# Pacing of the projection fillers across the attention phases: shares counted per unit and carried over phase boundaries, with phase 0 retuned

A Trainium2 kernel in Tile, reviewed for correctness before it was run.

## The reference

~~~python
import math
import jax, jax.numpy as jnp
from jax import lax
import numpy as np
D_MODEL = 1024
BATCH = 1
SEQ = 1024
DEPTH = 1
HEAD_DIM = 64
DIFF_HEADS = 4
DIFF_WIDTH = DIFF_HEADS * 2 * HEAD_DIM
NSA_HEADS = 8
NSA_KV_HEADS = 2
NSA_GROUP = NSA_HEADS // NSA_KV_HEADS
NSA_WIDTH = NSA_HEADS * HEAD_DIM
NSA_KV_WIDTH = NSA_KV_HEADS * HEAD_DIM
CMP_BLOCK = 32
CMP_STRIDE = 16
CMP_HIDDEN = 128
SEL_BLOCK = 64
SEL_TOPN = 16
WINDOW = 512
N_GATES = 3 * NSA_HEADS
Q_BLOCK = 128
SEL_Q_BLOCK = 32
MIX_WIDTH = DIFF_WIDTH + NSA_WIDTH
D_FF = -(-8 * D_MODEL // (3 * 256)) * 256
N_ALIBI = DIFF_HEADS + NSA_HEADS
LN_EPS = 1e-5
RMS_EPS = 1e-5
NEG_INF = -1e30
DEEPNORM_ALPHA = (2.0 * DEPTH) ** 0.25
DEEPNORM_BETA = (8.0 * DEPTH) ** -0.25
OFF_DQ = 0
OFF_DK = OFF_DQ + DIFF_WIDTH
OFF_DV = OFF_DK + DIFF_WIDTH
OFF_NQ = OFF_DV + DIFF_WIDTH
OFF_CK = OFF_NQ + NSA_WIDTH
OFF_CV = OFF_CK + NSA_KV_WIDTH
OFF_SK = OFF_CV + NSA_KV_WIDTH
OFF_SV = OFF_SK + NSA_KV_WIDTH
OFF_WK = OFF_SV + NSA_KV_WIDTH
OFF_WV = OFF_WK + NSA_KV_WIDTH
OFF_G = OFF_WV + NSA_KV_WIDTH
N_IN = OFF_G + N_GATES
kernel_name = "hybrid_diffattn_nsa_alibi_deepnorm"
def lambda_init(layer_idx):
    return 0.8 - 0.6 * math.exp(-0.3 * layer_idx)
def alibi_slopes():
    return jnp.asarray(2.0 ** (-8.0 * (np.arange(N_ALIBI) + 1) / N_ALIBI), dtype=jnp.float32)
def layer_norm(x, g, b):
    xf = x.astype(jnp.float32)
    mu = xf.mean(-1, keepdims=True)
    var = jnp.square(xf - mu).mean(-1, keepdims=True)
    return ((xf - mu) * lax.rsqrt(var + LN_EPS) * g.astype(jnp.float32) + b.astype(jnp.float32)).astype(x.dtype)
def rms_norm(x, g):
    xf = x.astype(jnp.float32)
    return (xf * lax.rsqrt(jnp.mean(xf * xf, -1, keepdims=True) + RMS_EPS) * g.astype(jnp.float32)).astype(x.dtype)
def masked_softmax(s, mask):
    s = jnp.where(mask, s.astype(jnp.float32), NEG_INF)
    return jax.nn.softmax(s, axis=-1) * mask
def diff_attention(q, k, v, lq1, lk1, lq2, lk2, subln_g, slopes, lam_init):
    B, T = q.shape[0], q.shape[1]
    dt = v.dtype
    f32 = jnp.float32
    lam = (jnp.exp(jnp.sum(lq1.astype(f32) * lk1.astype(f32)))
           - jnp.exp(jnp.sum(lq2.astype(f32) * lk2.astype(f32))) + lam_init)
    scale = HEAD_DIM ** -0.5
    nq = T // Q_BLOCK
    qb = q.reshape(B, nq, Q_BLOCK, DIFF_HEADS, 2, HEAD_DIM).swapaxes(0, 1)
    kpos = jnp.arange(T)
    def block(args):
        qi, q_blk = args
        qpos = qi * Q_BLOCK + jnp.arange(Q_BLOCK)
        dist = (qpos[:, None] - kpos[None, :]).astype(f32)
        s = jnp.einsum('bqhcd,bkhcd->bhcqk', q_blk, k).astype(f32) * scale
        s = s - slopes[None, :, None, None, None] * dist
        p = masked_softmax(s, dist >= 0)
        a = p[:, :, 0] - lam * p[:, :, 1]
        return jnp.einsum('bhqk,bkhe->bqhe', a.astype(dt), v)
    o = lax.map(block, (jnp.arange(nq), qb))
    o = o.swapaxes(0, 1).reshape(B, T, DIFF_HEADS, 2 * HEAD_DIM)
    o = (rms_norm(o, subln_g).astype(jnp.float32) * (1.0 - lam_init)).astype(dt)
    return o.reshape(B, T, DIFF_WIDTH)
def compress_kv(kv, pe, w1, w2):
    B, T = kv.shape[0], kv.shape[1]
    n_cmp = (T - CMP_BLOCK) // CMP_STRIDE + 1
    idx = jnp.arange(n_cmp)[:, None] * CMP_STRIDE + jnp.arange(CMP_BLOCK)[None, :]
    blk = kv[:, idx] + pe[None, None, :, None, :]
    blk = jnp.moveaxis(blk, 3, 2).reshape(B, n_cmp, NSA_KV_HEADS, CMP_BLOCK * HEAD_DIM)
    return jax.nn.gelu(blk @ w1) @ w2
def nsa_attention(q, ck, cv, sk, sv, wk, wv, gates, pe_k, w1_k, w2_k, pe_v, w1_v, w2_v, slopes):
    B, T = q.shape[0], q.shape[1]
    dt = q.dtype
    f32 = jnp.float32
    G, Hg = NSA_KV_HEADS, NSA_GROUP
    scale = HEAD_DIM ** -0.5
    t = jnp.arange(T)
    kc = compress_kv(ck, pe_k, w1_k, w2_k)
    vc = compress_kv(cv, pe_v, w1_v, w2_v)
    n_cmp = kc.shape[1]
    cmp_start = jnp.arange(n_cmp) * CMP_STRIDE
    mask_c = (cmp_start + CMP_BLOCK - 1)[None, :] <= t[:, None]
    s_c = jnp.einsum('btghd,bngd->btghn', q, kc) * scale
    p_cmp = masked_softmax(s_c, mask_c[None, :, None, None, :])
    o_cmp = jnp.einsum('btghn,bngd->btghd', p_cmp.astype(dt), vc)
    n_sel = T // SEL_BLOCK
    sel_start = jnp.arange(n_sel) * SEL_BLOCK
    overlap = ((cmp_start[:, None] <= sel_start[None, :] + SEL_BLOCK - 1)
               & (cmp_start[:, None] + CMP_BLOCK - 1 >= sel_start[None, :])).astype(f32)
    imp = jnp.einsum('btghn,ns->btgs', p_cmp, overlap)
    cur = t // SEL_BLOCK
    blk = jnp.arange(n_sel)
    forced = (blk[None, :] == 0) | (blk[None, :] == cur[:, None]) | (blk[None, :] == cur[:, None] - 1)
    future = blk[None, :] > cur[:, None]
    imp = jnp.where(forced[None, :, None, :], jnp.inf,
                    jnp.where(future[None, :, None, :], -jnp.inf, imp))
    top_n = min(SEL_TOPN, n_sel)
    _, sel_idx = lax.top_k(imp, top_n)
    ks_blk = sk.reshape(B, n_sel, SEL_BLOCK, G, HEAD_DIM).transpose(0, 3, 1, 2, 4)
    vs_blk = sv.reshape(B, n_sel, SEL_BLOCK, G, HEAD_DIM).transpose(0, 3, 1, 2, 4)
    nqc = T // SEL_Q_BLOCK
    qc = q.reshape(B, nqc, SEL_Q_BLOCK, G, Hg, HEAD_DIM).swapaxes(0, 1)
    ic = sel_idx.reshape(B, nqc, SEL_Q_BLOCK, G, top_n).swapaxes(0, 1)
    b_ix = jnp.arange(B)[:, None, None, None]
    g_ix = jnp.arange(G)[None, None, :, None]
    n_keys = top_n * SEL_BLOCK
    def sel_block(args):
        ci, q_blk, i_blk = args
        kg = ks_blk[b_ix, g_ix, i_blk].reshape(B, SEL_Q_BLOCK, G, n_keys, HEAD_DIM)
        vg = vs_blk[b_ix, g_ix, i_blk].reshape(B, SEL_Q_BLOCK, G, n_keys, HEAD_DIM)
        qpos = ci * SEL_Q_BLOCK + jnp.arange(SEL_Q_BLOCK)
        kpos = (i_blk[..., None] * SEL_BLOCK + jnp.arange(SEL_BLOCK)).reshape(B, SEL_Q_BLOCK, G, n_keys)
        dist = (qpos[None, :, None, None] - kpos).astype(f32)
        s = jnp.einsum('bqghd,bqgkd->bqghk', q_blk, kg).astype(f32) * scale
        s = s - slopes[None, None, :, :, None] * dist[:, :, :, None, :]
        p = masked_softmax(s, (dist >= 0)[:, :, :, None, :])
        return jnp.einsum('bqghk,bqgkd->bqghd', p.astype(dt), vg)
    o_sel = lax.map(sel_block, (jnp.arange(nqc), qc, ic))
    o_sel = o_sel.swapaxes(0, 1).reshape(B, T, G, Hg, HEAD_DIM)
    kwp = jnp.pad(wk, ((0, 0), (WINDOW, 0), (0, 0), (0, 0)))
    vwp = jnp.pad(wv, ((0, 0), (WINDOW, 0), (0, 0), (0, 0)))
    nq = T // Q_BLOCK
    qb = q.reshape(B, nq, Q_BLOCK, G, Hg, HEAD_DIM).swapaxes(0, 1)
    span = WINDOW + Q_BLOCK
    def win_block(args):
        qi, q_blk = args
        start = qi * Q_BLOCK
        kblk = lax.dynamic_slice_in_dim(kwp, start, span, axis=1)
        vblk = lax.dynamic_slice_in_dim(vwp, start, span, axis=1)
        qpos = start + jnp.arange(Q_BLOCK)
        kpos = start - WINDOW + jnp.arange(span)
        dist_i = qpos[:, None] - kpos[None, :]
        mask = (dist_i >= 0) & (dist_i < WINDOW) & (kpos >= 0)[None, :]
        dist = dist_i.astype(f32)
        s = jnp.einsum('bqghd,bkgd->bqghk', q_blk, kblk).astype(f32) * scale
        s = s - slopes[None, None, :, :, None] * dist[None, :, None, None, :]
        p = masked_softmax(s, mask[None, :, None, None, :])
        return jnp.einsum('bqghk,bkgd->bqghd', p.astype(dt), vblk)
    o_win = lax.map(win_block, (jnp.arange(nq), qb))
    o_win = o_win.swapaxes(0, 1).reshape(B, T, G, Hg, HEAD_DIM)
    o = gates[..., 0:1] * o_cmp + gates[..., 1:2] * o_sel + gates[..., 2:3] * o_win
    return o.reshape(B, T, NSA_WIDTH)
def setup_inputs(seed: int = 0) -> dict:
    key = jax.random.key(seed)
    ks = jax.random.split(key, 24)
    f32 = jnp.float32
    nrm = lambda k, shape, s: jax.random.normal(k, shape, f32) * s
    L = DEPTH
    col_scale = np.ones((N_IN,), np.float32)
    col_scale[OFF_DV:OFF_DV + DIFF_WIDTH] = DEEPNORM_BETA
    for off in (OFF_CV, OFF_SV, OFF_WV):
        col_scale[off:off + NSA_KV_WIDTH] = DEEPNORM_BETA
    w_in = nrm(ks[1], (L, D_MODEL, N_IN), D_MODEL ** -0.5) * jnp.asarray(col_scale)
    return {
        "x": nrm(ks[0], (BATCH, SEQ, D_MODEL), 1.0),
        "w_in": w_in,
        "diff_lq1": nrm(ks[2], (L, HEAD_DIM), 0.1),
        "diff_lk1": nrm(ks[3], (L, HEAD_DIM), 0.1),
        "diff_lq2": nrm(ks[4], (L, HEAD_DIM), 0.1),
        "diff_lk2": nrm(ks[5], (L, HEAD_DIM), 0.1),
        "diff_subln_g": 1.0 + nrm(ks[6], (L, 2 * HEAD_DIM), 0.02),
        "cmp_pe_k": nrm(ks[7], (L, CMP_BLOCK, HEAD_DIM), 0.02),
        "cmp_w1_k": nrm(ks[8], (L, CMP_BLOCK * HEAD_DIM, CMP_HIDDEN), (CMP_BLOCK * HEAD_DIM) ** -0.5),
        "cmp_w2_k": nrm(ks[9], (L, CMP_HIDDEN, HEAD_DIM), CMP_HIDDEN ** -0.5),
        "cmp_pe_v": nrm(ks[10], (L, CMP_BLOCK, HEAD_DIM), 0.02),
        "cmp_w1_v": nrm(ks[11], (L, CMP_BLOCK * HEAD_DIM, CMP_HIDDEN), (CMP_BLOCK * HEAD_DIM) ** -0.5),
        "cmp_w2_v": nrm(ks[12], (L, CMP_HIDDEN, HEAD_DIM), CMP_HIDDEN ** -0.5),
        "w_out": nrm(ks[13], (L, MIX_WIDTH, D_MODEL), MIX_WIDTH ** -0.5 * DEEPNORM_BETA),
        "ln1_g": 1.0 + nrm(ks[14], (L, D_MODEL), 0.02),
        "ln1_b": nrm(ks[15], (L, D_MODEL), 0.02),
        "w_gate": nrm(ks[16], (L, D_MODEL, D_FF), D_MODEL ** -0.5),
        "w_up": nrm(ks[17], (L, D_MODEL, D_FF), D_MODEL ** -0.5),
        "w_down": nrm(ks[18], (L, D_FF, D_MODEL), D_FF ** -0.5 * DEEPNORM_BETA),
        "ln2_g": 1.0 + nrm(ks[19], (L, D_MODEL), 0.02),
        "ln2_b": nrm(ks[20], (L, D_MODEL), 0.02),
    }
def reference(x, w_in, diff_lq1, diff_lk1, diff_lq2, diff_lk2, diff_subln_g,
              cmp_pe_k, cmp_w1_k, cmp_w2_k, cmp_pe_v, cmp_w1_v, cmp_w2_v,
              w_out, ln1_g, ln1_b, w_gate, w_up, w_down, ln2_g, ln2_b):
    B, T, _ = x.shape
    slopes = alibi_slopes()
    diff_slopes = slopes[:DIFF_HEADS]
    nsa_slopes = slopes[DIFF_HEADS:].reshape(NSA_KV_HEADS, NSA_GROUP)
    for l in range(DEPTH):
        h = x @ w_in[l]
        dq = h[..., OFF_DQ:OFF_DK].reshape(B, T, DIFF_HEADS, 2, HEAD_DIM)
        dk = h[..., OFF_DK:OFF_DV].reshape(B, T, DIFF_HEADS, 2, HEAD_DIM)
        dv = h[..., OFF_DV:OFF_NQ].reshape(B, T, DIFF_HEADS, 2 * HEAD_DIM)
        nq = h[..., OFF_NQ:OFF_CK].reshape(B, T, NSA_KV_HEADS, NSA_GROUP, HEAD_DIM)
        kv = lambda o: h[..., o:o + NSA_KV_WIDTH].reshape(B, T, NSA_KV_HEADS, HEAD_DIM)
        gates = jax.nn.sigmoid(h[..., OFF_G:N_IN].reshape(B, T, NSA_KV_HEADS, NSA_GROUP, 3))
        o_diff = diff_attention(dq, dk, dv, diff_lq1[l], diff_lk1[l], diff_lq2[l], diff_lk2[l],
                                diff_subln_g[l], diff_slopes, lambda_init(l))
        o_nsa = nsa_attention(nq, kv(OFF_CK), kv(OFF_CV), kv(OFF_SK), kv(OFF_SV), kv(OFF_WK), kv(OFF_WV),
                              gates, cmp_pe_k[l], cmp_w1_k[l], cmp_w2_k[l],
                              cmp_pe_v[l], cmp_w1_v[l], cmp_w2_v[l], nsa_slopes)
        mix = jnp.concatenate([o_diff, o_nsa], axis=-1) @ w_out[l]
        x = layer_norm(DEEPNORM_ALPHA * x + mix, ln1_g[l], ln1_b[l])
        ffn = (jax.nn.silu(x @ w_gate[l]) * (x @ w_up[l])) @ w_down[l]
        x = layer_norm(DEEPNORM_ALPHA * x + ffn, ln2_g[l], ln2_b[l])
    return x
_drawn_inputs = setup_inputs
def setup_inputs(seed=0):
    import zlib
    import numpy as np
    out = dict(_drawn_inputs(seed))
    spreads = {}
    factors = {'diff_lk2': 5.802,
     'diff_subln_g': 8.0,
     'cmp_pe_k': 8.0,
     'cmp_w1_k': 6.856,
     'cmp_w2_k': 6.579,
     'cmp_pe_v': 8.0,
     'cmp_w1_v': 2.935,
     'ln1_g': 2.759,
     'ln1_b': 2.766,
     'ln2_g': 2.836,
     'ln2_b': 2.95}
    for name, (base, spread) in spreads.items():
        noise = np.random.default_rng([zlib.crc32(name.encode()), seed]).standard_normal(out[name].shape)
        drawn = base * np.exp(spread * noise) if base else spread * noise
        out[name] = __import__('jax').numpy.asarray(drawn.astype(out[name].dtype))
    for name, factor in factors.items():
        out[name] = (out[name] * factor).astype(out[name].dtype)
    return out
~~~

## The kernel before

This version passed the check below.

Parts that the change does not touch are left out, as marked.

~~~python
import math
from contextlib import ExitStack
import numpy as np
import concourse.bass as bass
import concourse.tile as tile
from concourse import mybir
from concourse.masks import make_identity
from concourse._compat import with_exitstack
F32 = mybir.dt.float32
F32R = mybir.dt.float32r
AF = mybir.ActivationFunctionType
ALU = mybir.AluOpType
AX = mybir.AxisListType
P = 128
T = 1024
DM = 1024
NB = T // P
KT = DM // P
DFF = 2816
NF = DFF // P
NCMP = 63
NC = NCMP + 1
WIN_BLOCKS = 5
FILL_LATER = 2000
BIG = 1.0e30
ALPHA = float(np.float32(2.0 ** 0.25))
LAM_INIT = 0.8 - 0.6 * math.exp(-0.3 * 0)
SLOPES = [float(v) for v in (2.0 ** (-8.0 * (np.arange(12) + 1) / 12)).astype(np.float32)]
EPS = 1e-5
@with_exitstack
def layer_kernel(ctx: ExitStack, tc: tile.TileContext, xT, x, w_t, w_vg, w_dv, lam_in, subln,
                 pe, w1, w2, w_out, ln1, w_gate, w_up, w_down, ln2, out):
    nc = tc.nc
    const = ctx.enter_context(tc.tile_pool(name="const", bufs=1))
    big = ctx.enter_context(tc.tile_pool(name="big", bufs=8))
    slots = ctx.enter_context(tc.tile_pool(name="slots", bufs=1))
    psum = ctx.enter_context(tc.tile_pool(name="psum", bufs=1, space=bass.MemoryType.PSUM))
    dram = ctx.enter_context(tc.tile_pool(name="dram", bufs=1, space=bass.MemoryType.DRAM))
    def ps_s():
        return psum.tile([P, 512], F32, tag="S", name="psS", bufs=2)
    def ps_t():
        return psum.tile([P, 512], F32, tag="T", name="psT", bufs=3)
    def ps_o():
        return psum.tile([P, 512], F32, tag="O", name="psO", bufs=1)
    def ps_m():
        return psum.tile([P, 512], F32, tag="M", name="psM", bufs=2)
    def slot(n, dt=F32R, wide=False):
        w = 1024 + NC if n in (0, 6) else 1024
        t = slots.tile([P, w], dt, tag=f"slot{n}", name=f"slot{n}", bufs=1)
        return t if wide or w == 1024 else t[:, :1024]
    def w_tile(dt=F32R):
        return slots.tile([P, 1024], dt, tag="w", name="w", bufs=5)
    mix_d = dram.tile([NB, P, KT, P], F32, name="mix_d")
    wo_d = dram.tile([2, 4, P, 1024], F32, name="wo_d")
    x1_d = dram.tile([NB, P, DM], F32, name="x1_d")
    a_d = dram.tile([NF // 2, 7, P, 512], F32, name="a_d")
    t_d = dram.tile([NF // 2, 7, P, 512], F32, name="t_d")
    def split(src, hi, lo, l_eng="dve"):
        nc.scalar.copy(hi, src)
        eng = nc.vector if l_eng == "dve" else nc.gpsimd
        eng.tensor_sub(lo, src, hi.bitcast(F32))
    def load_split(src, hi, lo, n=1024, l_eng="dve", land=None, pieces=1):
        raw = land or w_tile(F32)
        for k in range(pieces):
# ... lines 65 to 67 left out
        return hi, lo
    def load_split_here(src, hi, lo, l_eng="dve", order=(0,)):
        n = 1024 // len(order)
        for k in order:
# ... lines 72 to 78 left out
    def big_tile(dt=F32R):
        return big.tile([P, 2, 1024], dt, tag="big", name="big")
# ... lines 81 to 87 left out
    ident = const.tile([P, P], F32, name="ident")
    make_identity(nc, ident)
    mhalf = const.tile([P, 8], F32, name="mhalf")
# ... lines 91 to 102 left out
    with ExitStack() as ctx_a:
        pa = ctx_a.enter_context(tc.tile_pool(name="pa", bufs=1))
        def small(shape, tag, bufs, dt=F32):
            return pa.tile(shape, dt, tag=tag, name=tag, bufs=bufs)
        def proj_rows(parts, n, i, ps, mm3=mm3):
            for wh, wl, k0, nk in parts:
                for kk in range(nk):
                    k = k0 + kk
# ... lines 111 to 131 left out
        w2s = const.tile([P, 2, 64], F32, name="w2s")
        pes = const.tile([P, 2, 16], F32, name="pes")
        vcc = [const.tile([P, P], F32R, name=f"vcc{g}") for g in range(2)]
        def compress(c, A):
# ... lines 136 to 145 left out
            for jh in range(2):
                w = t_tile(F32) if c else slot(4 + jh, F32)
                nc.sync.dma_start(w, w1[:, c, jh, :])
                w1s.append(w)
            hp = ps_m()
            for jh in range(2):
                for j in range(8):
                    nc.tensor.matmul(hp[:, :P], lhsT=w1s[jh][:, j * P:(j + 1) * P],
                                     rhs=blk[jh][:, j * P:(j + 1) * P],
                                     start=(jh == 0 and j == 0), stop=(jh == 1 and j == 7))
            xg = small([P, P], "tmp", 3)
            sg = small([P, P], "ms", 2)
# ... lines 158 to 191 left out
        dsel = pa.tile([P, 1024], F32, tag="dsel", name="dsel", bufs=1)
        dwin = pa.tile([P, 640], F32, tag="dwin", name="dwin", bufs=1)
        dcmp = pa.tile([P, NC + 56], F32, tag="dcmp", name="dcmp", bufs=1)
        qscale = pa.tile([P, 12], F32, tag="qscale", name="qscale", bufs=1)
        valid = pa.tile([P, 8], F32, tag="valid", name="valid", bufs=1)
        lam = pa.tile([P, 4], F32, tag="lam", name="lam", bufs=1)
        g08 = pa.tile([P, 1], F32, tag="g08", name="g08", bufs=1)
        gates = pa.tile([P, 8, 24], F32, tag="gates", name="gates", bufs=1)
        def masks():
            nc.gpsimd.iota(dsel, pattern=[[-1, 1024]], base=896, channel_multiplier=1,
                           allow_small_or_imprecise_dtypes=True)
            nc.gpsimd.affine_select(dsel, dsel, pattern=[[-1, 1024]], base=896, channel_multiplier=1,
                                    compare_op=ALU.is_ge, fill=BIG)
            nc.gpsimd.iota(dwin, pattern=[[-1, 640]], base=512, channel_multiplier=1,
                           allow_small_or_imprecise_dtypes=True)
            nc.gpsimd.affine_select(dwin, dwin, pattern=[[-1, 640]], base=512, channel_multiplier=1,
                                    compare_op=ALU.is_ge, fill=BIG)
            nc.gpsimd.affine_select(dwin, dwin, pattern=[[1, 640]], base=-1, channel_multiplier=-1,
                                    compare_op=ALU.is_ge, fill=BIG)
            nc.gpsimd.memset(dcmp, 0.0)
            nc.gpsimd.affine_select(dcmp, dcmp, pattern=[[-16, NC + 56]], base=865, channel_multiplier=1,
                                    compare_op=ALU.is_ge, fill=BIG)
            for n in range(12):
# ... lines 215 to 217 left out
            nc.gpsimd.memset(valid, 1.0)
            nc.gpsimd.affine_select(valid, valid, pattern=[[128, 8]], base=-31, channel_multiplier=1,
                                    compare_op=ALU.is_ge, fill=0.0)
            lv = small([P, 256], "tmp", 3).rearrange("p (n d) -> p n d", n=4)
# ... lines 222 to 235 left out
        def streamed(cols, n=1):
            return n * max(0.105, cols / 2400 + 0.0125)
        def row_ops(cols, n):
            return n * 0.24 + 0.00104 * cols
# ... lines 240 to 247 left out
        def scores(q, k, k0, width, dist, slope, m, t, cmp=None):
            c = NC if cmp else 0
            n = (c + width + 511) // 512
            w = -(-(c + width) // (32 * n)) * 32
            part, at = width - (n - 1) * w, 0
            m0 = None
            for h in range(n):
                ps = ps_s()
                ks = slice(k0 + at, k0 + at + part + c)
                mm = nc.tensor.matmul(ps[:, :c + part], lhsT=q[0], rhs=k[:, ks], start=True, stop=False)
                if h == 0:
                    marks.append(mm.ins)
                nc.tensor.matmul(ps[:, :c + part], lhsT=q[1], rhs=k[:, ks], start=False, stop=True)
                if c:
                    k0 += c
                    nc.vector.tensor_tensor_reduce(out=cmp[0], in0=ps[:, :c], in1=cmp[1], scale=slope, scalar=3.0e38,
                                                   op0=ALU.add, op1=ALU.min, accum_out=cmp[2])
                m1 = m if h == n - 1 else pa.tile([P, 1], F32, tag="m0", name="m0", bufs=4)
                nc.vector.tensor_tensor_reduce(out=t[:, at:at + part], in0=ps[:, c:c + part],
                                               in1=dist[:, at:at + part], scale=slope,
                                               scalar=3.0e38 if h == 0 else m0, op0=ALU.add, op1=ALU.min,
                                               accum_out=m1)
                at, part, c, m0 = at + part, w, 0, m1
        def t_tiles(width):
            if width <= 512:
                t = pa.tile([P, 1024], F32, tag="t", name="t", bufs=6)
                return [t[:, 0:512], t[:, 512:1024]]
            return [pa.tile([P, 1024], F32, tag="t", name="t", bufs=6) for _ in range(2)]
        def exps(t, width, m, r):
            nc.scalar.activation(t[:, :width], t[:, :width], AF.Exp, bias=m, scale=-1.0, accum_out=r)
        def pt_tile(dt=F32R):
            return pa.tile([P, 1024], dt, tag="pt", name="pt", bufs=3)
# ... lines 280 to 299 left out
        def nsa_units(p, qt, K, V):
# ... lines 301 to 304 left out
            def make(i, kind):
# ... lines 306 to 309 left out
                def front():
# ... lines 311 to 314 left out
                    if kind == 0:
                        pc = pa.tile([P, 2, NC], F32, tag="pc", name="pc", bufs=3)
                        ts.append(pc)
                    for a in range(2):
                        ms, rs = ([t[:, n:n + 1] for n in (a, 2 + a)] for t in (m, r))
# ... lines 320 to 326 left out
                    for a in range(2):
                        for n, t in ((1 + kind, ts[a][:, :width]), (0, pc[:, a, :] if kind == 0 else None)):
                            if t is not None:
                                gc = heads[a] * 3 + n
                                c = a if n else 2 + a
                                nc.gpsimd.tensor_scalar(t, t, r[:, c:c + 1], gates[:, i, gc:gc + 1],
                                                        op0=ALU.mult, op1=ALU.mult)
                def back(fill):
                    if kind == 0:
                        state["po"] = po = ps_o()
# ... lines 337 to 339 left out
                    for jj in range(0, nb, 2):
                        js = range(jj, min(jj + 2, nb))
                        pt = transposed([ts[a][:, j * P:(j + 1) * P] for j in js for a in range(2)])
                        for n, j in enumerate(js):
                            v = V[kind][:, (j0 + j) * P:(j0 + j + 1) * P]
                            last = kind == 1 and j == nb - 1
                            nc.tensor.matmul(po[:, :256], lhsT=v, rhs=pt[:, 0, n * 256:(n + 1) * 256],
                                             start=False, stop=False)
# ... lines 348 to 357 left out
                n = -(-cols // 512)
                pe = n * streamed(cols / n, 4) + streamed(P, 2 * nb + 2 * (1 - kind)) + streamed(256, 2 * nb + 1 - kind)
                dve = 2 * row_ops(width, n) + nb // 2 * 0.69 + nb % 2 * 0.42 + (0.58 if kind else 1.19)
                return front, back, (pe, dve)
            return [make(i, kind) for i in range(NB) for kind in range(2)]
        late = []
        def diff_units(h, qt, kd, V):
            slope = SLOPES[h]
            state = {}
            def make(i):
                hf, i4 = divmod(i, 4)
                width = (i + 1) * P
                ts = []
                def front():
                    m = small([P, 2], "m", 4)
                    if ("r0", hf) not in state:
# ... lines 374 to 385 left out
                    nc.gpsimd.tensor_add(ts[0][:, cut:width], ts[0][:, cut:width], ts[1][:, cut:width])
                def back(fill):
                    if ("od", hf) not in state:
                        state["od", hf] = small([P, 4, P], "od", 2), small([P, 4], "ss", 2), []
# ... lines 390 to 401 left out
                    nc.scalar.activation(tmp, po[:, :P], AF.Square, accum_out=ss[:, i4:i4 + 1])
                    done.append(i)
                    if len(done) == 4:
                        late.append(lambda: finish(orow, ss, state["r0", hf]))
                def finish(orow, ss, r0):
                    nc.vector.tensor_mul(r0, r0, r0)
# ... lines 408 to 420 left out
                n = -(-width // 512)
                pe = n * streamed(width / n, 4) + streamed(P, i + 1) + streamed(4 * P, i + 1)
                dve = 2 * row_ops(width, n) + 0.00075 * width + 1.4
                return front, back, (pe, dve)
            return [make(i) for i in range(NB)]
        there = set()
# ... lines 427 to 433 left out
        def k_fill(n, where, out, halves=(0, 1)):
            def steps():
                if 0 in halves:
                    out.extend([slot(m) for m in where])
                    out.append(load_split(w_t[n], *w_tiles(), l_eng="pool", pieces=2))
                for hf in halves:
                    yield from proj_steps(out[2], hf, evac_k(out))
                    there.add((n, hf))
            return steps, 5.2 * len(halves)
        def q_tile():
            return pa.tile([P, 1024], F32R, tag="q", name="q", bufs=4)
        def q_fill(n, hf, qt, tiles=w_tiles):
            def steps():
                if hf == 0:
                    qt.append(load_split(w_t[n], *tiles(), l_eng="pool", pieces=2))
                w = qt[0]
                def done(_, ps):
                    q = [q_tile() for _ in range(2)]
                    evac_q(q, qscale[:, n - 4:n - 3], ps)
                    qt.append(q)
                yield from proj_steps(w, hf, done)
                there.add((n, hf))
            return steps, 5.2
        dv_parts = {}
        def dv_fill(pair, where, out, blocks, tiles):
            def steps():
                if pair not in dv_parts:
                    dv_parts[pair] = [(*load_split(w_dv[pair, :, kk, :], *tiles(kk), l_eng="pool", pieces=2), 4 * kk, 4)
                                      for kk in range(2)]
                parts = dv_parts[pair]
                for i in blocks:
                    if i % 4 == 0:
                        out.append(slot(where[i // 4], F32))
                    ps = ps_m()
                    yield from proj_rows(parts, 256, i, ps, proj_mm3)
                    nc.scalar.copy(out[i // 4][:, (i % 4) * 256:(i % 4 + 1) * 256], ps[:, :256])
                    there.add(("v", pair, i))
# ... lines 471 to 485 left out
        def out_start(i):
            acc[i] = slot((8, 9, 10, 11, 4, 2, 3, 5)[i], F32)
            nc.sync.dma_start(acc[i], x[i * P:(i + 1) * P, :])
            mix_rows[i] = load_split_here(mix_d[i].rearrange("p k t -> p (k t)"), *w_tiles(),
                                           "dve" if i < 4 else "pool", order=(1, 0))
        def out_half(i, nh, ps):
            m = mix_rows[i]
# ... lines 493 to 517 left out
        def layer_norm(y, store=None, vector_only=False, st=None):
# ... lines 519 to 521 left out
            mv = const.tile([P, 4], F32, tag="mv", name="mv", bufs=2)
# ... lines 523 to 535 left out
            nc.scalar.activation(y, y, AF.Identity, bias=mv[:, 3:4], scale=mv[:, 2:3])
            nc.gpsimd.tensor_mul(y, y, lnp[0])
            nc.vector.tensor_add(y, y, lnp[1])
            if store is not None:
                nc.sync.dma_start(store, y)
        def norm_stats(y, st, hf):
            if st is None:
                st = const.tile([P, 2, 6], F32, tag="st", name="st", bufs=4)
            nc.vector.bn_stats(st[:, hf, :], y[:, hf * 512:(hf + 1) * 512])
            return st
        def ln_fill(rows):
            def steps():
                norm_params(ln1)
                for i in rows:
                    norm1(i)
                yield 0.0
            return steps, 0.0
        def t_tile(dt=F32R):
            return pa.tile([P, 1024], dt, tag="t", name="t", bufs=6)
        warm = ps_o()
        for _ in range(8):
            nc.tensor.matmul(warm[:, :P], lhsT=ident, rhs=ident, start=True, stop=True)
        xs[0, 0], raw_x = big_tiles(), slot(0, F32)
        w3 = [w_tiles(), w_tiles(), (t_tile(), t_tile())]
        raw_w = [w_tile(F32), slot(8, F32), slot(9, F32)]
        def piece(src, raw, t, k, l_eng="dve"):
            cs = slice(k * 512, (k + 1) * 512)
            nc.sync.dma_start(raw[:, cs], src[:, cs])
            split(raw[:, cs], t[0][:, cs], t[1][:, cs], l_eng)
        piece(xT[0, 0], raw_x, xs[0, 0], 0)
        for n in range(3):
            piece(w_t[n], raw_w[n], w3[n], 0)
        piece(xT[0, 0], raw_x, xs[0, 0], 1)
        load_x(0, 1, 2)
        for n in range(3):
            piece(w_t[n], raw_w[n], w3[n], 1, "pool" if n else "dve")
        for hf in range(2):
            for kp in range(KT // 2):
                if hf or kp > 1:
                    load_x(hf, kp)
        nc.sync.dma_start(w2s, w2)
        nc.sync.dma_start(pes, pe)
        masks()
        A = [[t_tile(F32) for _ in range(2)] for _ in range(2)]
        KC, K = [slot(0, wide=True)], []
        K.append([KC[0][:, NC:], slot(1)])
        evacs = (evac_c(A[0]), evac_c(A[1]), evac_k(K[0]))
        for hf in range(2):
            ps3 = [f() for f in (ps_s, ps_m, ps_t)]
            for k in range(KT):
                ks = slice(k * P, (k + 1) * P)
                for n in range(3):
                    mm3(ps3[n], w3[n][0][:, ks], w3[n][1][:, ks], *x_at(k, hf * 512, 512), k == 0, k == KT - 1)
            for n in range(3):
                evacs[n](hf, ps3[n])
        qn = [[] for _ in range(4)]
        qd = [[] for _ in range(4)]
        kd = [[] for _ in range(4)]
        vd = [[], []]
        first_q = q_fill(4, 0, qn[0], lambda: [q_tile(), q_tile()])[0]()
        next(first_q)
        vg_parts = []
        for k0, nk in ((0, 3), (3, 3), (6, 2)):
            n = nk * 280
            hi, lo = w_tiles() if k0 == 6 else [slot(8 + 2 * (k0 // 3) + a) for a in range(2)]
            load_split(w_vg[:, k0 * 280:k0 * 280 + n], hi, lo, n)
            vg_parts.append((hi, lo, k0, nk))
        for _ in first_q:
            pass
        gelu = [compress(c, A[c]) for c in range(2)]
        KC.append(slot(6, wide=True))
        K.append([KC[1][:, NC:], slot(7)])
        V = [[slot(n) for n in sl] for sl in ((2, 3), (4, 5))]
        def vg_row(i, ps, mm3=mm3):
            yield from proj_rows(vg_parts, 280, i, ps, mm3)
            for n in range(4):
                kind, g = divmod(n, 2)
                dst = V[kind][g][:, i * P:(i + 1) * P]
                split(ps[:, n * 64:(n + 1) * 64], dst[:, 0:64], dst[:, 64:128])
            row = gates[:, i, :]
            nc.scalar.activation(row, ps[:, 256:280], AF.Exp, scale=-1.0)
            nc.vector.tensor_scalar(row, row, 1.0, None, op0=ALU.add)
            nc.vector.reciprocal(row, row)
            if i == 0:
                nc.vector.tensor_scalar(row[:, 0:24:3], row[:, 0:24:3], valid[:, 0:1], None, op0=ALU.mult)
            there.add(("vg", i))
        def vg_fill(i):
            return lambda: vg_row(i, ps_m(), proj_mm3), 3.1
        for i in range(3):
            for _ in vg_row(i, ps_t()):
                pass
        for c in range(2):
            compress_out(c, gelu[c])
        made = {}
        def nsa(p, blocks):
            if ("nsa", p) not in made:
                made["nsa", p] = nsa_units(p, qn[p], [KC[p // 2], K[p // 2][1]], [V[0][p // 2], V[1][p // 2]])
            return [(*u, {(4 + p, i // 4)} | {(3, hf) for hf in range(i // 4 + 1) if p > 1}
                     | {("vg", j) for j in range(i + 1)})
                    for i in blocks for u in made["nsa", p][2 * i:2 * i + 2]]
        def diff(h, blocks):
            if h not in made:
                made[h] = diff_units(h, qd[h], kd[h], vd[h // 2])
            return [(*made[h][i], {(8 + 2 * h, i // 4)} | {(9 + 2 * h, hf) for hf in range(i // 4 + 1)}
                     | {("v", h // 2, j) for j in range(i + 1)}) for i in blocks]
        def qf(p, hf):
            return q_fill(4 + p, hf, qn[p])
        def kf(hf):
            return k_fill(3, (), K[1], (hf,))
        def qdf(h, hf, tiles=w_tiles):
            return q_fill(8 + 2 * h, hf, qd[h], tiles)
        def kdf(h, hf):
            return k_fill(9 + 2 * h, ((0, 1), (2, 4))[h % 2], kd[h], (hf,))
        def dvf(pair, blocks):
            tiles = [lambda kk: w_tiles(), lambda kk: [slot(n) for n in ((10, 11), (3, 5))[kk]]][pair]
            return dv_fill(pair, ((8, 9), (6, 7))[pair], vd[pair], blocks, tiles)
        held = []
        def finish_held():
            while held:
                held.pop(0)()
        def held_fill():
            def steps():
                tc.cur_priority -= FILL_LATER
                finish_held()
                tc.cur_priority += FILL_LATER
                yield 0.0
            return steps, 0.0
        phases = [
            ([(nsa, 0, (2, 1, 0, 3, 4, 5, 6, 7))],
             [vg_fill(3), vg_fill(4), qf(0, 1), vg_fill(5), vg_fill(6), vg_fill(7), qf(1, 0), kf(0), kf(1)],
             2, 1.25, 80, 16),
            ([(nsa, 1, range(8))],
             [qf(1, 1), wo_copy(0), dvf(0, range(8)), qf(2, 0)], 2, 1, 80, 8),
            ([(nsa, 2, range(7))],
             [qf(2, 1), kdf(0, 0), wo_copy(1), qf(3, 0), kdf(0, 1)], 2, 1, 60, 8),
            ([(nsa, 2, (7,)), (nsa, 3, (1, 0, 2, 3, 5, 4, 6, 7))],
             [qf(3, 1), qdf(0, 0), kdf(1, 0), kdf(1, 1)], 2, 1, 60, 8),
            ([(diff, 0, (2, 1, 0, 3, 5, 4, 6, 7))],
             [qdf(0, 1), qdf(1, 0), dvf(1, range(4))], 1, 1.25, 200, None),
            ([(diff, 1, range(8))],
             [qdf(1, 1), kdf(2, 0), qdf(2, 0), kdf(2, 1)], 1, 1.4, 60, None),
            ([(diff, 2, range(4))],
             [kdf(3, 0), kdf(3, 1), qdf(3, 0)], 2, 1.25, 130, None),
            ([(diff, 3, range(4))],
             [qdf(2, 1), dvf(1, range(4, 8))], 2, 1.25, 60, None),
            ([(diff, 2, (4, 7, 6, 5))],
             [wo_fill(0), qdf(3, 1), wo_fill(1), held_fill(), out_fill(0, False), out_fill(1, False)], 2, 1.25, 40, None),
            ([(diff, 3, range(4, 8))],
             [ln_fill((0, 1)), out_fill(2, True), out_fill(3, True)], 2, 0.9, 60, None),
        ]
        pending = []
        def finish_unit(pump, later):
            held.extend(late)
            late.clear()
            if pending:
                back, base, size = pending.pop(0)
                tc.cur_priority += later
                back(lambda part: pump and pump(base + part * size))
                tc.cur_priority -= later
            finish_held()
        for parts, fillers, look, ahead, later, passed[0] in phases:
            units = [u for make, head, blocks in parts for u in make(head, blocks)]
            given = sum(f[1] for f in fillers)
            even = (given + sum(u[2][0] for u in units)) / sum(u[2][1] for u in units)
            parts = [max(0.2, even * u[2][1] - u[2][0]) for u in units]
            rate = given / sum(parts[:-1]) * ahead
            queue = [f[0] for f in fillers]
            run = {"gen": None, "spent": 0.0}
            def step():
                if run["gen"] is None:
                    if not queue:
                        return False
                    run["gen"] = queue.pop(0)()
                tc.cur_priority += FILL_LATER
                c = next(run["gen"], None)
                tc.cur_priority -= FILL_LATER
                if c is None:
                    run["gen"] = None
                else:
                    run["spent"] += c
                return True
            def pump(at):
                while run["spent"] < at * rate and step():
                    pass
            at = 0.0
            for (front, back, _, needs), cost in zip(units, parts):
                while not needs <= there:
                    assert step()
                    while run["gen"]:
                        step()
                front()
                pending.append((back, at, cost))
                while len(pending) > look:
                    finish_unit(pump, later)
                at += cost
            while step():
                pass
            pending = [(p[0], 0.0, 0.0) for p in pending]
        while pending or late:
            finish_unit(None, 60)
    pb = ctx.enter_context(tc.tile_pool(name="pb", bufs=1, reuse_waits="tile"))
    LO, HI = slice(0, 512), slice(512, 1024)
    def x_tile(name):
        return [pb.tile([P, 4, 512], F32R, tag=name, name=name)]
    def x_big():
        return [big_tile().rearrange("p a (b n) -> p (a b) n", n=512)]
    def x_slots(n):
        return [w_tile().rearrange("p (k n) -> p k n", n=512) for _ in range(n)]
    X = {n: (x_tile(f"x{n}h"), x_tile(f"x{n}l")) for n in ("11", "21")}
    def x_put(name, i, rows):
        tp = ps_t()
        for k in range(4):
            nc.tensor.transpose(tp[:, k * P:(k + 1) * P], rows[:, k * P:(k + 1) * P], ident)
        src = tp.rearrange("p (k t) -> p k t", t=P)
        h, l = X[name]
        n = 4 // len(h)
        cs = slice((i % 4) * P, (i % 4 + 1) * P)
        for j in range(len(h)):
            split(src[:, j * n:(j + 1) * n], h[j][:, :, cs], l[j][:, :, cs])
    def half_tile(n):
        return pb.tile([P, 512], F32, tag=f"half{n}", name=f"half{n}")
    def x_sums(i):
        b11, b21 = acc[i - 4][:, LO], acc[i - 4][:, HI]
        b12, b22 = acc[i][:, LO], acc[i][:, HI]
        t3, t2 = half_tile(2 * (i % 2)), half_tile(2 * (i % 2) + 1)
        nc.vector.tensor_sub(b11, b12, b11)
        nc.vector.tensor_sub(t3, b22, b12)
        x_put("T3", i, t3)
        nc.vector.tensor_sub(t2, b22, b11)
        x_put("T2", i, t2)
        nc.gpsimd.tensor_sub(b21, b21, t2)
    def out_half_now(i, nh, ps):
        for _ in out_half(i, nh, ps):
            pass
    for i in (4, 5):
        out_start(i)
    for i in range(4):
        x_put("11", i, acc[i][:, LO])
        x_put("21", i, acc[i][:, HI])
        if i == 2:
            for nh in range(2):
                out_half_now(4, nh, ps_s())
            norm1(4)
    for n in ("T3", "T2"):
        X[n] = (x_tile(f"x{n}h"), x_tile(f"x{n}l"))
    for nh in range(2):
        out_half_now(5, nh, ps_m())
    x_sums(4)
    norm1(5)
    for i in (6, 7):
        out_start(i)
    for nh in range(2):
        out_half_now(6, nh, ps_s())
    x_sums(5)
    norm1(6)
    for nh in range(2):
        out_half_now(7, nh, ps_m())
    x_sums(6)
    norm1(7, vector_only=True)
    turns = {"banks": 0, "gate": 0}
    def banks():
        turns["banks"] += 1
        return [ps_s(), ps_s(), ps_m(), ps_m()] if turns["banks"] % 2 else [ps_o(), ps_t(), ps_t(), ps_t()]
    def product(bank, op, name, more=False):
        for k in range(4):
            n = 4 // len(X[name][0])
            bh, bl = (t[k // n][:, k % n, :] for t in X[name])
            ks = slice(k * P, (k + 1) * P)
            mm3(bank, op[0][:, ks], op[1][:, ks], bh, bl, not more and k == 0, k == 3, more)
    def one_op(n, src):
        t = slot(n)
        split(src, t[:, LO], t[:, HI])
        return t[:, LO], t[:, HI]
    def two_ops(raw):
        t = big_tiles()
        split(raw, *t)
        return [[v[:, part] for v in t] for part in (LO, HI)]
    def gate_up(u, w, f, sa):
        raw1, raw2 = slot((6, 7)[u % 2], F32), slot(0, F32) if u % 2 else w_tile(F32)
        nc.sync.dma_start(raw1, w[f])
        nc.sync.dma_start(raw2, w[f + 1])
        a11, a12, a21, a22 = raw1[:, LO], raw1[:, HI], raw2[:, LO], raw2[:, HI]
        c11, c12, c21, u_ = banks()
        places = (5, 10, 9) if u == 1 else (4, 2, 3)
        o11, o12 = two_ops(raw1)
        product(c11, o11, "11")
        nc.scalar.copy(sa, c11)
        product(c11, o12, "21", True)
        yield c11
        sb, sc = half_tile(2), half_tile(3)
        nc.vector.tensor_sub(a21, a11, a21)
        o3 = one_op(places[0], a21)
        yield
        nc.vector.tensor_sub(a21, a22, a21)
        nc.vector.tensor_add(a11, a21, a11)
        nc.vector.tensor_sub(a12, a12, a21)
        o1, o4 = two_ops(raw1)
        o2 = one_op(places[1], a21)
        o22 = one_op(places[2], a22)
        product(c21, o3, "T3")
        nc.scalar.copy(sb, c21)
        product(c12, o1, "T1")
        nc.scalar.copy(sc, c12)
        nc.gpsimd.tensor_add(sb, sb, sc)
        product(c12, o4, "22", True)
        product(u_, o2, "T2")
        nc.vector.tensor_add(sa, u_, sa)
        nc.gpsimd.tensor_add(sb, sb, sa)
        nc.vector.tensor_add(sc, c12, sa)
        product(c21, o22, "T4", True)
        nc.vector.tensor_add(sa, c21, sa)
        yield (c11, sc), (sa, sb)
    def gate_tile():
        turns["gate"] += 1
        return slot((1, 8, 5)[(turns["gate"] - 1) % 3], F32)
    def down_weights(p):
        f1, f2 = slot(11, F32), slot(9, F32)
        nc.sync.dma_start(f1, w_down[2 * p])
        nc.sync.dma_start(f2, w_down[2 * p + 1])
        for n, t in ((0, f1[:, LO]), (1, f2[:, LO]), (2, f2[:, HI])):
            nc.sync.dma_start(t_d[p, n], t)
        nc.vector.tensor_sub(f1[:, HI], f2[:, HI], f1[:, HI])
        nc.vector.tensor_add(f1[:, LO], f1[:, HI], f1[:, LO])
        nc.vector.tensor_sub(f2[:, HI], f2[:, HI], f1[:, LO])
        nc.vector.tensor_sub(f2[:, LO], f2[:, LO], f1[:, LO])
        for n, t in ((1, f2[:, HI]), (2, f1[:, LO]), (3, f1[:, HI]), (4, f2[:, LO])):
            nc.sync.dma_start(t_d[p, 2 + n], t)
    def hidden_operands(p, g):
# ... lines 864 to 874 left out
    for p in range(NF // 2):
# ... lines 876 to 887 left out
        if p == 0:
# ... lines 889 to 892 left out
            for i in range(4):
                x_put("T4", i, acc[i][:, HI])
        for t, cs in zip(g, next(gate)):
            for c, part in zip(cs, (LO, HI)):
                nc.scalar.activation(t[:, part], c, AF.Silu)
        if p > 0:
            next(up)
# ... lines 900 to 904 left out
        for n in range(2):
            for c, part in zip(cu[n], (LO, HI)):
                eng = nc.vector if (n, part) == (0, LO) else nc.gpsimd
                eng.tensor_mul(g[n][:, part], c, g[n][:, part])
        hidden_operands(p, g)
    A_AT = {1: 0, 2: 1, 4: 2, 5: 3, 6: 4, 7: 5, 3: 6}
    B_AT = {1: 0, 2: 1, 3: 2, 5: 3, 6: 4, 7: 5, 4: 6}
    n_step = [0]
    X_TAGS = ["x11h", "x11l", "x21h", "x21l", "xT3h", "xT3l", "xT2h", "xT2l"]
    PLACES = X_TAGS[:6] + ["big"] * 4 + X_TAGS[6:] + ["big"] * 4
# ... lines 915 to 917 left out
    def down_operand(n, p, where):
        op = big_tile() if where == "big" else pb.tile([P, 2, 1024], F32R, tag=where, name="op")
# ... lines 920 to 927 left out
    NP = NF // 2
    def down(n, bs, more=False):
        for p in range(NP):
            op = down_operand(n, p, place())
            for j in range(4):
                mm_down(bs[j], op, j, not more and p == 0, p == NP - 1, more)
    def halves(*n):
        return [t[:, part] for t in [slot(k, F32) for k in n] for part in (LO, HI)]
    def not_before(src, *tiles):
        for t in tiles:
            nc.vector.tensor_copy(t[:, 0:1], src[:, 0:1])
    def residual(i, t, after):
        acc[i] = t
        not_before(after, t)
        nc.sync.dma_start(t, x1_d[i])
    def add_to(i, part, src):
        dst = acc[i][:, part]
        nc.vector.scalar_tensor_tensor(dst, dst, ALPHA, src, op0=ALU.mult, op1=ALU.add)
    us, ws = halves(5, 9), halves(10, 11)
# ... lines 947 to 971 left out
    for p in range(NP):
        op = down_operand(7, p, X_TAGS[p % 8])
        for j in range(4):
            mm_down(bs[j], op, j, p == 0, p == NP - 1, False)
        ops.append(down_operand(4, p, "big" if p < 8 else X_TAGS[p - 5]))
    st = []
    for j in range(4):
# ... lines 979 to 982 left out
        s = const.tile([P, 3, 6], F32, tag="st3", name="st3", bufs=4)[:, :3 if j == 3 else 2, :]
        nc.vector.bn_stats(s[:, s.shape[1] - 1, :], acc[j + 4][:, HI])
        st.append(s)
    bs = banks()
    for j in range(4):
# ... lines 988 to 1000 left out
def _layout(inputs):
# ... lines 1002 to 1004 left out
    OFF_DQ, OFF_DK, OFF_DV, OFF_NQ = 0, 512, 1024, 1536
    OFF_CK, OFF_CV, OFF_SK, OFF_SV, OFF_WK, OFF_WV, OFF_G = 2048, 2176, 2304, 2432, 2560, 2688, 2816
# ... lines 1007 to 1014 left out
    w_dv = np.stack([_cols(w, OFF_DV + 256 * n, 256).reshape(P, 2, 1024) for n in range(2)])
    pe = np.stack([a["cmp_pe_" + c][0].reshape(16, P).T for c in "kv"], axis=1)
    w1 = np.stack([a["cmp_w1_" + c][0].reshape(2, 8, P, P).transpose(2, 0, 1, 3).reshape(P, 2, 1024)
                   for c in "kv"], axis=1)
    w2 = np.stack([a["cmp_w2_" + c][0] for c in "kv"], axis=1)
    tiles = lambda m: m.reshape(KT, P, NF, P).transpose(2, 1, 0, 3).reshape(NF, P, KT * P)
    return {
        "xT": x.T.reshape(4, 2, P, 2, 512).transpose(3, 0, 2, 1, 4).reshape(2, 4, P, 1024),
# ... lines 1023 to 1027 left out
        "subln": a["diff_subln_g"][0].reshape(P, 1),
        "pe": pe,
        "w1": w1,
        "w2": w2,
# ... lines 1032 to 1038 left out
def kernel(**inputs):
# ... lines 1040 to 1043 left out
    for name, a in _layout(inputs).items():
        a = np.ascontiguousarray(a)
        arrays[f"in_{name}_dram"] = a
        args.append(nc.dram_tensor(f"in_{name}_dram", a.shape, mybir.dt.from_np(a.dtype), kind="ExternalInput").ap())
    args.append(nc.dram_tensor("out_0_dram", (T, DM), F32, kind="ExternalOutput").ap())
# ... lines 1049 to 1053 left out
~~~

## The change

The loop over phases interleaves projection, copy and output work ("fillers") with the attention units so that TensorE and VectorE stay evenly loaded. The change counts the units whose back halves really run within a phase, including those still pending from the previous one, and gives each its own share of filler work through `share(work)` and a running `due`. Units carried over a phase boundary therefore also get fillers beside them, instead of none. Phase 0 now uses the same settings as its neighbour, `2, 1, 80, 8`.

~~~diff
--- before.py
+++ after.py
@@ -662,9 +662,9 @@
             return steps, 0.0
         phases = [
             ([(nsa, 0, (2, 1, 0, 3, 4, 5, 6, 7))],
              [vg_fill(3), vg_fill(4), qf(0, 1), vg_fill(5), vg_fill(6), vg_fill(7), qf(1, 0), kf(0), kf(1)],
-             2, 1.25, 80, 16),
+             2, 1, 80, 8),
             ([(nsa, 1, range(8))],
              [qf(1, 1), wo_copy(0), dvf(0, range(8)), qf(2, 0)], 2, 1, 80, 8),
             ([(nsa, 2, range(7))],
              [qf(2, 1), kdf(0, 0), wo_copy(1), qf(3, 0), kdf(0, 1)], 2, 1, 60, 8),
@@ -687,21 +687,22 @@
         def finish_unit(pump, later):
             held.extend(late)
             late.clear()
             if pending:
-                back, base, size = pending.pop(0)
+                back, work = pending.pop(0)
                 tc.cur_priority += later
-                back(lambda part: pump and pump(base + part * size))
+                back(lambda part: pump and pump(part, work))
                 tc.cur_priority -= later
             finish_held()
         for parts, fillers, look, ahead, later, passed[0] in phases:
             units = [u for make, head, blocks in parts for u in make(head, blocks)]
+            beside = [p[1] for p in pending] + [u[2] for u in units][:-look]
             given = sum(f[1] for f in fillers)
-            even = (given + sum(u[2][0] for u in units)) / sum(u[2][1] for u in units)
-            parts = [max(0.2, even * u[2][1] - u[2][0]) for u in units]
-            rate = given / sum(parts[:-1]) * ahead
+            even = (given + sum(pe for pe, _ in beside)) / sum(dve for _, dve in beside)
+            share = lambda w: max(0.2, even * w[1] - w[0])
+            rate = given / sum(map(share, beside)) * ahead
             queue = [f[0] for f in fillers]
-            run = {"gen": None, "spent": 0.0}
+            run = {"gen": None, "spent": 0.0, "due": 0.0}
             def step():
                 if run["gen"] is None:
                     if not queue:
                         return False
@@ -713,25 +714,24 @@
                     run["gen"] = None
                 else:
                     run["spent"] += c
                 return True
-            def pump(at):
-                while run["spent"] < at * rate and step():
+            def pump(part, work):
+                while run["spent"] < run["due"] + part * share(work) * rate and step():
                     pass
-            at = 0.0
-            for (front, back, _, needs), cost in zip(units, parts):
+                if part > 0.999:
+                    run["due"] += share(work) * rate
+            for front, back, work, needs in units:
                 while not needs <= there:
                     assert step()
                     while run["gen"]:
                         step()
                 front()
-                pending.append((back, at, cost))
+                pending.append((back, work))
                 while len(pending) > look:
                     finish_unit(pump, later)
-                at += cost
             while step():
                 pass
-            pending = [(p[0], 0.0, 0.0) for p in pending]
         while pending or late:
             finish_unit(None, 60)
     pb = ctx.enter_context(tc.tile_pool(name="pb", bufs=1, reuse_waits="tile"))
     LO, HI = slice(0, 512), slice(512, 1024)
~~~

## The check

The check is the build for the chip, then a run in the instruction-level simulator with its race detector on. The run must end, and the outputs must be finite and agree with the reference within bounds. The ways it can end:

A. it passes
B. a data race: two accesses to the same memory (SBUF, PSUM or DRAM) that nothing orders, a PSUM bank conflict among them
C. a semaphore race: a wait that different increments can meet, or an increment or clear that is not ordered with a wait and can change what the wait sees
D. deadlock or hang: instructions wait on each other for ever, whether the build finds the cycle, the simulator stops, or the run times out
E. NaN or inf turns up in an output or on the way
F. wrong values: finite, but they differ from the reference by more than the check allows
G. a read of memory that was never written or still holds another tile's data, or an access out of bounds
H. the build refuses the kernel: no space, an operand or instruction that the hardware rules do not allow, or a check of the builder such as low-precision accumulation
I. the chip stops the program with an error

## The review, before the run

**What moves.** The order of the fillers among themselves is unchanged, because each phase still drains its queue with `while step(): pass`. Only their place between fronts and backs changes. The largest move is at a phase boundary. The old code reset pending units to `(p[0], 0.0, 0.0)`, so `pump` never stepped in their backs. Now they pump the next phase's queue.

**Tuple and closure changes.** `pending` holds `(back, work)` everywhere. `beside` matches the backs finished in a phase, also where `look` goes 2→1→2. `share` and `even` bind to the current phase. Safe.

**Tag `w`, `psM`, big tiles.** Fillers allocate these in an unchanged sequence. Safe.

**K and V slots.** `kdf` reuses slots 0/1 and 2/4 only after the old readers are emitted. `dvf(1, ...)` reuses slots 3 and 5, which the last two nsa backs read. By estimate those backs get about 7.9 of filler work, while `dvf` starts after 10.4. Safe.

**Tag `q`, four buffers.** In phase 4 `qdf(1, 0)` may now be emitted before diff 0 block 3 reads the older pair. Its evacuation then waits for score matmuls that stand later in the code. Those scores need only `psS`, `t` and earlier backs, none of which wait on that evacuation. No cycle found.

**`passed[0]` 16→8.** `marks` holds scores already emitted, so an ordering derived from it should point backwards. Its user is not shown.

**`mix_d`, head 3, rows 0–511: the least trusted place.** In `diff_units` the fourth back of a half only does `late.append(lambda: finish(...))`. `finish` presumably normalises the rows and stores them to `mix_d`. It is emitted one `finish_unit` later, or earlier by `held_fill()`, which stands before `out_fill(0, False)` for exactly that purpose.

Phase 8 begins with diff 3 blocks 2 and 3 pending. The emission is:
1. front of diff 2 block 4, then back of diff 3 block 2;
2. front of block 7, then back of diff 3 block 3, which appends `finish` to `late`;
3. front of block 6, then `held.extend(late)` and back of diff 2 block 4.

Before the change, filling began in step 3 with `finish` already in `held`. Now it begins in step 1.

Numbers, as (pe, dve): block 2 (1.68, 2.97), block 3 (2.23, 3.33), diff 2 block 4 (2.82, 4.17), block 7 (4.45, 5.26). The sums are 11.2 and 15.7. `wo_fill` has no evident matmul work, so its cost is taken as 0. `out_fill` is two 512-column halves, about 10.4. So `given` ≈ 26, `even` ≈ 2.36, and the two pending shares are 5.3 and 5.6. At `ahead` 1.25 that gives `due` 6.7 and then 13.7.

The queue reaches `held_fill` at 5.2, after `qdf(3, 1)`. It is therefore consumed in step 1 or 2 with `held` lacking this `finish`, and it does nothing useful. `out_fill(0)` then runs `out_start(0)`, which loads `mix_d[0]` before head 3's part is written. `out_fill(1)` follows at about 15.6, inside the step 3 back, still ahead of `finish_held()`. If `out_fill` cost only 5.2, `due` after step 2 would be about 8.5, still past 5.2.

Nothing gates this: `there` covers only unit needs. Tile orders accesses in code order, so it makes the later store wait for the read. That gives no race, and no deadlock. The load takes DRAM bytes never written, which the simulator fills with NaN. The DMA in `load_split_here` reads them as float32, on the way to the ScalarE copy, the output projection and the layer norm.

**Numerics otherwise.** No arithmetic changes.

Chances: A 9%, B 2%, C 1%, D 7%, E 60%, F 7%, G 12%, H 1%, I 1%.

Forecast: E

## The result

The version produced NaN or inf.

~~~text
NonfiniteError: mix_d_69 has 16384 nan elements, 25%
~~~

## The repair

A later version passed the same check. Against the failing version:

~~~diff
--- before.py
+++ after.py
@@ -396,18 +396,19 @@
                             c = (j % 4) * 256 + (h % 2) * P
                             nc.tensor.matmul(po[:, :P], lhsT=pt[:, n * P:(n + 1) * P], rhs=V[j // 4][:, c:c + P],
                                              start=(j == 0), stop=(j == i))
                         fill((j4 + len(js)) / (i + 1))
                     tmp = small([P, P], "ms", 2)
                     nc.vector.tensor_copy(orow[:, i4, :], po[:, :P])
                     nc.scalar.activation(tmp, po[:, :P], AF.Square, accum_out=ss[:, i4:i4 + 1])
                     done.append(i)
                     if len(done) == 4:
+                        there.add(("row", h, hf))
                         late.append(lambda: finish(orow, ss, state["r0", hf]))
                 def finish(orow, ss, r0):
                     nc.vector.tensor_mul(r0, r0, r0)
                     nc.vector.tensor_scalar(r0, r0, EPS, None, op0=ALU.mult)
                     nc.vector.scalar_tensor_tensor(ss, ss, 1.0 / P, r0, op0=ALU.mult, op1=ALU.add)
                     nc.gpsimd.tensor_tensor(ss, ss, mhalf[:, :4], op=ALU.pow)
                     nc.vector.tensor_mul(orow, orow, ss.unsqueeze(2).to_broadcast([P, 4, P]))
                     tp = ps_t()
                     for n in range(4):
@@ -650,22 +651,24 @@
             tiles = [lambda kk: w_tiles(), lambda kk: [slot(n) for n in ((10, 11), (3, 5))[kk]]][pair]
             return dv_fill(pair, ((8, 9), (6, 7))[pair], vd[pair], blocks, tiles)
         held = []
         def finish_held():
             while held:
                 held.pop(0)()
         def held_fill():
             def steps():
                 tc.cur_priority -= FILL_LATER
+                held.extend(late)
+                late.clear()
                 finish_held()
                 tc.cur_priority += FILL_LATER
                 yield 0.0
-            return steps, 0.0
+            return steps, 0.0, {("row", h, 0) for h in range(4)}
         phases = [
             ([(nsa, 0, (2, 1, 0, 3, 4, 5, 6, 7))],
              [vg_fill(3), vg_fill(4), qf(0, 1), vg_fill(5), vg_fill(6), vg_fill(7), qf(1, 0), kf(0), kf(1)],
              2, 1, 80, 8),
             ([(nsa, 1, range(8))],
              [qf(1, 1), wo_copy(0), dvf(0, range(8)), qf(2, 0)], 2, 1, 80, 8),
             ([(nsa, 2, range(7))],
              [qf(2, 1), kdf(0, 0), wo_copy(1), qf(3, 0), kdf(0, 1)], 2, 1, 60, 8),
             ([(nsa, 2, (7,)), (nsa, 3, (1, 0, 2, 3, 5, 4, 6, 7))],
@@ -694,25 +697,25 @@
                 tc.cur_priority -= later
             finish_held()
         for parts, fillers, look, ahead, later, passed[0] in phases:
             units = [u for make, head, blocks in parts for u in make(head, blocks)]
             beside = [p[1] for p in pending] + [u[2] for u in units][:-look]
             given = sum(f[1] for f in fillers)
             even = (given + sum(pe for pe, _ in beside)) / sum(dve for _, dve in beside)
             share = lambda w: max(0.2, even * w[1] - w[0])
             rate = given / sum(map(share, beside)) * ahead
-            queue = [f[0] for f in fillers]
+            queue = [(f[0], f[2] if len(f) > 2 else set()) for f in fillers]
             run = {"gen": None, "spent": 0.0, "due": 0.0}
             def step():
                 if run["gen"] is None:
-                    if not queue:
+                    if not queue or not queue[0][1] <= there:
                         return False
-                    run["gen"] = queue.pop(0)()
+                    run["gen"] = queue.pop(0)[0]()
                 tc.cur_priority += FILL_LATER
                 c = next(run["gen"], None)
                 tc.cur_priority -= FILL_LATER
                 if c is None:
                     run["gen"] = None
                 else:
                     run["spent"] += c
                 return True
             def pump(part, work):
~~~

## Which parts matter

Each of these was run through the same check:

- only the part of the repair at lines 405 to 405 (from `late.append(lambda: finish(orow, ss, state["r0", hf]))`) of the failing version: produced NaN or inf, as before
- only the part of the repair at lines 659 to 659 (from `finish_held()`) of the failing version: produced NaN or inf, as before
- only the part of the repair at lines 662 to 662 (from `return steps, 0.0`) of the failing version: produced NaN or inf, as before
- the repair without its part at lines 659 to 659 (from `finish_held()`) of the failing version: passed the check
- the repair without its part at lines 662 to 662 (from `return steps, 0.0`) of the failing version: produced NaN or inf, as before

## Why

**The fault.** `held_fill()` has to emit the deferred `finish` of head 3's first half before `out_fill(0, False)` reads `mix_d`. After the change it can be pulled from the queue before that `finish` exists, and nothing in the code holds it back.

**How `finish` is deferred.** In `diff_units`, the back of the fourth finished block of a half appends `finish` to `late`, after all of its `fill(...)` calls. The next `finish_unit` moves it to `held` with `held.extend(late)`. It is emitted by `finish_held()` after that unit's back, or earlier by `held_fill()`.

**Before the change.** Units carried over a boundary were reset to `(p[0], 0.0, 0.0)`, so `pump` took no step in their backs. Phase 8 enters with diff 3 blocks 2 and 3 pending. Its fillers began only in the third back, that of diff 2 block 4, when `finish` was already in `held`. The zeros thus also enforced an order.

**After the change.** The carried backs call `pump(part, work)` with a real share. No share is clamped, so the shares sum to `given` and `rate` is `ahead`, 1.25. By the review's estimate `due` is about 6.7 after the first carried back and 13.7 after the second. `held_fill` stands behind about 5.2 of work. It runs in one of these two backs, while neither `late` nor `held` contains head 3's `finish`, and so it does nothing for that head. `out_fill(0, False)` then starts, and its load of `mix_d` precedes the store in code order.

**The message.** `order=(1, 0)` makes `n = 1024 // len(order)` equal to 512, so one load piece is 128 × 512 = 65536 elements. The reported 16384 NaN elements are 128 × 128, one of the four k-slices in that piece, which is 25%. In the reference's concatenation order the four diff heads fill one such half, which fits exactly one missing head; the kernel's own layout of `mix_d` is not printed.

**What repairs it.** Three parts work together:
- `there.add(("row", h, hf))` marks a half whose `finish` has been queued.
- The set returned by `held_fill` demands the marks for half 0 of all four heads.
- The new queue code with `queue[0][1] <= there` refuses to start the head filler until its set is met. The `out_fill`s behind it wait as well.

The first filler call after the mark is inside the next back, where `held.extend(late)` has already run. The store is then emitted before the load, so this is a cure and not a silenced check.

The runs agree. The repair without the returned set still gives NaN. The set alone gives NaN, because the failing version's queue reads only `f[0]`. The mark alone also gives NaN, since nothing consults it.

**What does not matter.** Line 659, `held.extend(late)` with `late.clear()` inside `held_fill`, is not needed: the repair passes without it. Alone it fails, because `late` is still empty of this `finish` when `held_fill` is pulled too early. The phase 0 setting `2, 1, 80, 8` stays in the passing version and is not the cause.

**Not settled.** The queue lines alone, and the repair without the mark, were not run. The message does not name the head, the block row or which carried back pulled the filler. Head 3 follows from the emission order, and the costs of `wo_fill` and `out_fill` are estimates.

## On a chip

Yes, by the code: the load of `mix_d` is placed before the store of one head's rows, so a chip would read whatever bytes that DRAM held and carry them into the output projection and layer norm. What unwritten DRAM holds there is not shown; it need not be NaN, so the harm could appear as finite wrong values.

## The review in hindsight

The review named both the letter and the mechanism. The deciding step was to list the emission of phase 8 with the two carried units and compare where filling starts: "Before the change, filling began in step 3 with `finish` already in `held`. Now it begins in step 1." It then checked that no guard remained: "Nothing gates this: `there` covers only unit needs." The repair adds exactly such a gate.

The arithmetic held up although `out_fill`'s cost was left out of the listing: the review tried 10.4 and 5.2, and `due` passed 5.2 both times. The message fits its prediction, since one 128 × 128 slice of a 512-column piece is one head's missing part. It also separated this from a race or deadlock by noting that code order makes the later store wait for the read. No real flaw is visible.

## What to carry to other kernels

When a change lets filler work run in places where it was held at zero, list every deferred write and every filler that reads its result, and count out which is emitted first. A scheduler that orders accesses by code order gives no protection when the read is emitted before the write. A flush step that relies on being called late enough needs an explicit condition: here flushing one more list did not help, while gating the filler on a mark set by the producer did.
